# A change to a kernel

A Trainium2 kernel in raw Bass. Each change is traced through the code before it is run; then its result is given, and at the end why.

## The inputs

From the reference program:

~~~python
D_MODEL = 1024
BATCH = 1
SEQ = 256
DEPTH = 2
HEAD_DIM = 64
POOL_WINDOWS = (2, 4, 8, 16)
POOL_GROUPS = 4
POOL_GROUP_DIM = 64
POOL_WIDTH = POOL_GROUPS * POOL_GROUP_DIM
DIFF_HEADS = 4
DIFF_V_DIM = 2 * HEAD_DIM
DIFF_QK_WIDTH = DIFF_HEADS * 2 * HEAD_DIM
DIFF_WIDTH = DIFF_HEADS * DIFF_V_DIM
SB_HEADS = 4
SB_WIDTH = SB_HEADS * HEAD_DIM
FOX_HEADS = 4
FOX_WIDTH = FOX_HEADS * HEAD_DIM
N_BRANCHES = 4
BRANCH_WIDTHS = (POOL_WIDTH, DIFF_WIDTH, SB_WIDTH, FOX_WIDTH)
MIX_WIDTH = POOL_WIDTH + DIFF_WIDTH + SB_WIDTH + FOX_WIDTH
IN_SPLITS = (POOL_WIDTH,
             DIFF_QK_WIDTH, DIFF_QK_WIDTH, DIFF_WIDTH,
             SB_WIDTH, SB_WIDTH, SB_WIDTH,
             FOX_WIDTH, FOX_WIDTH, FOX_WIDTH, FOX_HEADS,
             N_BRANCHES * D_MODEL)
D_IN = sum(IN_SPLITS)
D_FF = -(-(8 * D_MODEL) // (3 * 256)) * 256
Q_BLOCK = 128
ROPE_THETA = 10000.0
NORM_EPS = 1e-6
kernel_name = 'hybrid_gated_parallel_mixers'
_drawn_inputs = setup_inputs
def setup_inputs(seed: int = 0) -> dict:
    key = jax.random.key(seed)
    ks = jax.random.split(key, 22)
    branch_row_scale = jnp.concatenate(
        [jnp.full((w,), w ** -0.5, jnp.float32) for w in BRANCH_WIDTHS])[:, None]
    return {
        'x': _normal(ks[0], (BATCH, SEQ, D_MODEL), 1.0),
        'attn_norm': 1.0 + _normal(ks[1], (DEPTH, D_MODEL), 0.02),
        'ffn_norm': 1.0 + _normal(ks[2], (DEPTH, D_MODEL), 0.02),
        'w_in': _normal(ks[3], (DEPTH, D_MODEL, D_IN), D_MODEL ** -0.5),
        'b_gate': _normal(ks[4], (DEPTH, N_BRANCHES, D_MODEL), 0.1),
        'b_forget': 3.0 + _normal(ks[5], (DEPTH, FOX_HEADS), 0.5),
        'pool_w': _normal(ks[6], (DEPTH, POOL_GROUPS, POOL_GROUP_DIM, POOL_GROUP_DIM), POOL_GROUP_DIM ** -0.5),
        'pool_scale': 1.0 + _normal(ks[7], (DEPTH, POOL_WIDTH), 0.02),
        'diff_q_norm': 1.0 + _normal(ks[8], (DEPTH, HEAD_DIM), 0.02),
        'diff_k_norm': 1.0 + _normal(ks[9], (DEPTH, HEAD_DIM), 0.02),
        'diff_subln': 1.0 + _normal(ks[10], (DEPTH, DIFF_V_DIM), 0.02),
        'lam_q1': _normal(ks[11], (DEPTH, HEAD_DIM), 0.1),
        'lam_k1': _normal(ks[12], (DEPTH, HEAD_DIM), 0.1),
        'lam_q2': _normal(ks[13], (DEPTH, HEAD_DIM), 0.1),
        'lam_k2': _normal(ks[14], (DEPTH, HEAD_DIM), 0.1),
        'fox_q_norm': 1.0 + _normal(ks[15], (DEPTH, HEAD_DIM), 0.02),
        'fox_k_norm': 1.0 + _normal(ks[16], (DEPTH, HEAD_DIM), 0.02),
        'w_branch': _normal(ks[17], (DEPTH, MIX_WIDTH, D_MODEL), 1.0) * branch_row_scale,
        'w_out': _normal(ks[18], (DEPTH, D_MODEL, D_MODEL), D_MODEL ** -0.5),
        'w_ffn_up': _normal(ks[19], (DEPTH, D_MODEL, 2 * D_FF), D_MODEL ** -0.5),
        'w_ffn_down': _normal(ks[20], (DEPTH, D_FF, D_MODEL), D_FF ** -0.5),
    }
def setup_inputs(seed=0):
    import zlib
    import numpy as np
    out = dict(_drawn_inputs(seed))
    spreads = {}
    factors = {'ffn_norm': 3.148,
     'pool_scale': 4.962,
     'diff_q_norm': 5.343,
     'diff_k_norm': 5.142,
     'diff_subln': 5.259,
     'lam_q1': 2.732,
     'lam_q2': 2.81,
     'lam_k2': 2.675,
     'fox_q_norm': 8.0,
     'fox_k_norm': 8.0}
    for name, (base, spread) in spreads.items():
        noise = np.random.default_rng([zlib.crc32(name.encode()), seed]).standard_normal(out[name].shape)
        drawn = base * np.exp(spread * noise) if base else spread * noise
        out[name] = __import__('jax').numpy.asarray(drawn.astype(out[name].dtype))
    for name, factor in factors.items():
        out[name] = (out[name] * factor).astype(out[name].dtype)
    return out
~~~

## The kernel

This version passes the check below. Parts that the changes do not touch are left out, as marked.

~~~python
import math
from contextlib import ExitStack
import numpy as np
import concourse.bass as bass
from concourse import mybir
F32 = mybir.dt.float32
F32R = mybir.dt.float32r
BF16 = mybir.dt.bfloat16
I32 = mybir.dt.int32
ALU = mybir.AluOpType
ACT = mybir.ActivationFunctionType
AX_X = mybir.AxisListType.X
P = 128
TT = 2
SEQ = TT * P
DEPTH = 2
D = 1024
KD = D // P
HD = 64
# ... lines 20 to 23 left out
OFF = dict(u=0, dq=256, dk=768, dv=1280, sq=1792, sv=2304, fk=2816, f=3328, gate=3332)
REACH = 144
LINE = 2048
# ... lines 27 to 29 left out
ITEMS = [
    ("dq", "w_in", [(OFF["dq"], 512)], KD),
# ... lines 32 to 34 left out
    ("fkfv", "w_in", [(OFF["fk"], 512)], KD),
# ... lines 36 to 38 left out
ITEMS += [(("gate", g), "w_in", [(OFF["gate"] + g * NC, NC)], KD) for g in range(8)]
# ... lines 40 to 75 left out
GROUPS = {FIRST["dq"]: 4, LAST[("out", 1)] - 3: 4, FIRST[("ffg", 0)]: 4, U - 4: 4}
# ... lines 77 to 80 left out
MASKS_AT = 12
AHEAD = 4
assert (OFF["gate"] + 8 * NC, U) == (7428, 144)
G0 = FIRST[("gate", 0)]
B0 = FIRST[("branch", 0, 0)]
O0 = FIRST[("out", 0)]
F0 = FIRST[("ffg", 0)]
JOBS = [("diff", h) for h in range(4)] + [("fox", p) for p in range(2)]
def timetable(*entries):
    table = {}
    for slot, stage, *args in entries:
        table.setdefault(slot, []).append((stage, *args))
    return table
MIXING_PE = [
# ... lines 95 to 102 stand in the diff
BIAS_AT = [G0 + 1 + 4 * g for g in range(8)]
PE_MID = {0: [("tr_norm", "attn", 1, 0), ("tr_norm", "attn", 1, 1)],
          F0 - 4: [("tr_norm", "ffn", 0, 0)],
          F0: [("tr_norm", "ffn", 1, 0), ("tr_norm", "ffn", 1, 1)]}
PE_NEXT = ("tr_norm", "attn", 0, 0)
QK_BANKS = {"dq": "TO", "dk": "AB"}
def stage_parts(stage, *args):
    if stage == "tr_norm":
        which, t, b = args
        return [((stage, which, t, b), "ABTO"[2 * t + b])]
    if stage == "tr_qk":
        return [((stage, args[0], t), QK_BANKS[args[0]][t]) for t in range(TT)]
    if stage == "tr_ss":
        return [((stage, t), "TO"[t]) for t in range(TT)]
    if stage in ("cum", "pool_a", "pool_b", "tr_forget"):
        return [((stage,), "T")]
    if stage in ("sb_scores", "sb_sums"):
        return [((stage, args[0]), "AB")]
    if stage == "sb_out":
        return [((stage, args[0]), "O")]
    if stage == "scores":
# ... lines 124 to 130 stand in the diff
STAGE_EVENTS = [e for e, _ in stage_parts(*PE_NEXT)]
for _u in range(U):
    for _s in PE_TIMETABLE.get(_u, []) + PE_MID.get(_u, []):
        STAGE_EVENTS += [e for e, _ in stage_parts(*_s)]
QUAD = 32
NQUAD = P // QUAD
FF_BLOCKS = [4] * NPAIR + [2]
FF_DONE = [FIRST[("ffu", _p)] + 4 for _p in range(NPAIR)] + [LAST["fflast"] + 1]
# ... lines 139 to 148 stand in the diff
for _s, _at in PROBS_AT.items():
    for _u, _way in zip(_at, ("probs_out", "probs_back")):
        SPREAD_AT.setdefault(_u, []).append((_s, _way))
for _p, _u in enumerate(FF_TURN):
    for _a in range(NQUAD):
        SPREAD_AT.setdefault(_u + AHEAD + _a, []).append((("act", _p), _a))
EARLY = [name for g, size in GROUPS.items() for name, last in LAST.items() if g <= last < g + size]
MIXING_ACT = [
    (4, "qk_norm", "dq"), (8, "ss"), (10, "ss_evac"), (11, "lambda_sums"), (14, "qk_norm", "dk"), (14, "sb_logs", 0),
    (14, "sb_split", 0), (16, "sb_weights", 0), (19, "svfq"), (20, "sb_logs", 1), (21, "sb_split", 1), (21, "sb_evac", 0),
# ... lines 159 to 168 stand in the diff
    (14, "qk_norm", "dk"), (14, "sb_mask", 0), (14, "sb_split", 0), (16, "turn", "dq"), (19, "sb_mask", 1),
    (20, "sb_split", 1), (22, "sb_evac", 0), (23, "qk_evac", "dq"), (24, "qk_evac", "dk"), (25, "sb_evac", 1),
    (25, "maxima", "diff", 0), (27, "softmax", "diff", 0), (27, "probs_turn", "diff", 0), (29, "pf"), (29, "fox_norm"),
    (29, "fox_forget"), (30, "maxima", "diff", 1), (32, "softmax", "diff", 1), (32, "probs_turn", "diff", 1), (32, "gate", 0),
# ... lines 173 to 183 stand in the diff
             (1, "norm_evac", "attn", 1, 0), (1, "norm_evac", "attn", 1, 1), (1, "squares", "attn", 1)]
    ffn = [(F0 - 3, "residual", "out", 0, 0), (F0 - 3, "gain", "ffn", 0, 0),
           (F0 - 3, "residual", "out", 0, 1), (F0 - 3, "gain", "ffn", 0, 1),
           (F0 - 1, "residual", "out", 1, 0), (F0 - 1, "gain", "ffn", 1, 0),
           (F0 - 1, "norm_evac", "ffn", 0, 0),
           (F0, "residual", "out", 1, 1), (F0, "gain", "ffn", 1, 1), (F0, "norm_evac", "ffn", 0, 1), (F0, "squares", "ffn", 0),
           (F0 + 1, "norm_evac", "ffn", 1, 0), (F0 + 1, "norm_evac", "ffn", 1, 1), (F0 + 1, "squares", "ffn", 1), (F0 + 2, "norm_ffn")]
    for p in range(NPAIR):
        ffn += [(FIRST[("ffu", p)], "ff_gate", p)]
    ffn += [(FF_DONE[NPAIR], "ff_gate", NPAIR)]
    for p, u in enumerate(FF_DONE):
        ffn += [(u, "ff_up", p), (FF_TURN[p], "act_turn", p), (FF_TURN[p] + 6, "act_evac", p)]
    ffn += [(U - 3, "residual", "down", 0, 0), (U - 3, "gain", "attn", 0, 0),
            (U - 3, "residual", "down", 0, 1), (U - 3, "gain", "attn", 0, 1),
# ... lines 198 to 202 left out
DVE_ORDER = evacuations(MIXING_DVE, *BRANCHES)
ACT_TIMETABLE, DVE_TIMETABLE = timetable(*ACT_ORDER), timetable(*DVE_ORDER)
def evac_events(order):
    out = []
    for _, *s in order:
        if s[0] == "norm_evac":
            out += [("norm", *s[1:])]
        elif s[0] == "pool_evac_b":
# ... lines 211 to 213 left out
        elif s[0] == "pv_evac" and s[1] == "fox":
            out += [("fox", s[2])]
        elif s[0] == "diff_evac":
            out += [("diff", s[1])]
        elif s[0] == "merged_evac":
# ... lines 219 to 250 left out
def build(nc, x, attn_norm, ffn_norm, w_in, b_gate, w_branch, w_out, w_ffn_up, w_ffn_down, consts, params, turned_x, out):
# ... lines 252 to 258 left out
    with ExitStack() as ctx:
# ... lines 260 to 270 left out
        def nth(semaphore, layer, event):
            order_in_layer = event_order[id(semaphore)]
            if layer == 0 and event in first_norm:
                return first_norm[event]
            return layer * len(order_in_layer) + order_in_layer[event] + more_in_first[id(semaphore)]
# ... lines 276 to 282 left out
        wide = sb("wide", [P, TT, 4 * D])
# ... lines 284 to 307 left out
        oT = [sb("oT_hi", [P, 10, SEQ], F32R, mixing, LINE), sb("oT_lo", [P, 10, SEQ], F32R, mixing, LINE)]
        queries = [sb(f"queries_{part}", [P, 4, SEQ], F32R, mixing, LINE) for part in ("hi", "lo")]
        keys = [sb(f"keys_{part}", [P, 4, SEQ], F32R, mixing) for part in ("hi", "lo")]
        qT = {"dq": queries, "dk": keys, "fq": queries, "fk": keys}
# ... lines 312 to 317 left out
        foxes = {"fq": fox_gained[:, :, 0:256], "fk": fox_gained[:, :, 256:512]}
# ... lines 319 to 322 left out
        forget_window = {(w, t): forget_rows[:, 8 * i + 4 * t:8 * i + 4 * t + P] for i, w in enumerate(("fq", "fk")) for t in range(TT)}
        forgets = {w: forget_rows[:, 8 * i:8 * i + P].rearrange("p (h r) -> p h r", h=4)[:, :, 0:8]
                   .rearrange("p h (t f) -> p t h f", t=TT) for i, w in enumerate(("fq", "fk"))}
        forgetsT = {"fq": queries[0][:, 2, :], "fk": keys[0][:, 2, :]}
# ... lines 327 to 331 left out
        probs_of = {"diff": [probs_diff[:, :]], "fox": [sb1[:, 0, :], sb1[:, 1, :]]}
# ... lines 333 to 340 left out
        def xn(which, t):
            at, width = {"dq": (2048, 512), "dk": (0, 512), "fq": (512, 256), "fk": (768, 256), "fox": (512, 512)}[which]
# ... lines 343 to 360 left out
        def turning(stage):
            kind = stage if isinstance(stage, str) else stage[0]
            blocks = FF_BLOCKS[stage[1]] if kind == "act" else 4
            return (*{"act": normed_place, "dq": unused, "diff": late, "merged": late}.get(kind, early), blocks)
        probs_turning = {**{("diff", h): wide[:, 0, 3072 + 384 * (h % 2):3456 + 384 * (h % 2)] for h in range(4)},
                         **{("fox", p): wide[:, 0, 3072:3840] for p in range(2)}}
        probs_spread = {**{("diff", h): wide[:, h % 2, 2048:2432] for h in range(4)},
                        ("fox", 0): wide[:, 1, 3072:3840], ("fox", 1): probs_room[:, 384:1152]}
        def probs_blocks(job):
            return probs_spread[job].rearrange("p (g i k q) -> p i k g q", g=NQUAD, i=1 if job[0] == "diff" else 2, k=3)
# ... lines 371 to 385 left out
        bank = {"A": bankAB[:, 0, :], "B": bankAB[:, 1, :], "T": bankT[:, :], "O": bankO[:, :]}
# ... lines 387 to 394 left out
        stage_done = signal("stage_done", STAGE_EVENTS, -2 * TT)
        lhs_hi = signal("lhs_hi", evac_events(ACT_ORDER), KD - 2 - 2 * TT)
        lhs_lo = signal("lhs_lo", evac_events(DVE_ORDER), KD - 2 * TT)
# ... lines 398 to 405 left out
        bias_loaded = [sem("bias_loaded0"), sem("bias_loaded1")]
# ... lines 407 to 410 left out
        squares = signal("squares", [(w, t) for w in ("dq", "dk", "fq", "fk") for t in range(TT)])
        normed = signal("normed", [(w, t) for w in ("dq", "dk", "fox") for t in range(TT)])
        rotated = signal("rotated", [(w, t) for w in ("dq", "dk", "fq", "fk") for t in range(TT)])
# ... lines 414 to 419 left out
        turned = [(w, t) for w in ("dq", "dk") for t in range(TT)] + ["fq", "fk"]
# ... lines 421 to 437 left out
        o_d_ready = signal("o_d_ready", range(4))
# ... lines 439 to 442 left out
        gate_ready = signal("gate_ready", [(g, t) for g in range(8) for t in range(TT)])
# ... lines 444 to 465 left out
        dram_probs = {(kind, h): nc.dram_tensor(f"probs_{kind}{h}", (NQUAD, QUAD, NQUAD, (1 if kind == "diff" else 2) * 96), F32, kind="Internal").ap()
# ... lines 467 to 491 left out
        def probs_from_dram(engine, layer, job):
            if job in (("diff", 2), ("diff", 3)):
                engine.wait_ge(probsT_ready, nth(probsT_ready, layer, job[1] - 2))
            if job == ("fox", 1):
                engine.wait_ge(stage_done, nth(stage_done, layer, ("pv", "diff", 3)))
# ... lines 497 to 505 left out
        def released_by(name, t):
            return {
                "dq": (normed, ("dq", t)), "pf": (u_ready, t), "dk": (normed, ("dk", t)), "ss": (ss_staged, t),
                "svfq": (squares, ("fq", t)), "fkfv": (squares, ("fk", t)), "dv": (v_ready, ("dv", t)),
                "gate": (gate_ready, (name[1], t)), "branch": (gated, (*name[1:], t)),
# ... lines 511 to 515 left out
        def _(sp):
# ... lines 517 to 531 left out
            def load_turned_x(e):
                part = slice(KD + e * 2 * SEQ, KD + (e + 1) * 2 * SEQ)
# ... lines 534 to 539 left out
            tiles = w_in[0, 2 * P:4 * P, OFF["dq"]:OFF["dq"] + NC].rearrange("(k p) n -> k p n", p=P)
# ... lines 541 to 600 left out
            for t, j in ((0, 0), (0, 1), (1, 0)):
                half = slice(j * NC, (j + 1) * NC)
# ... lines 603 to 608 left out
        def _(pool):
# ... lines 610 to 617 left out
            pool.memset(forgets["fk"][:, :, :, 0:2], 1.0).then_inc(fills_ready, 1)
# ... lines 619 to 622 left out
            for layer in range(DEPTH):
# ... lines 624 to 633 left out
                def rotate(which, t):
                    i = ("dq", "dk").index(which)
# ... lines 636 to 647 left out
                def fox_gain(which, t):
                    i = 2 + ("fq", "fk").index(which)
# ... lines 650 to 653 left out
                for which in ("dq", "dk"):
                    for t in range(TT):
                        rotate(which, t)
                for which in ("fq", "fk"):
# ... lines 658 to 676 left out
        def _(act):
# ... lines 678 to 690 left out
            def lhs_part(layer, event, dst, src, scale=None):
                ins = act.activation(dst, src, ACT.Copy) if scale is None else act.activation(dst, src, ACT.Copy, scale=scale)
                ins.then_inc(lhs_hi, 1)
# ... lines 694 to 703 left out
            def norm_evac(layer, which, t, b):
                act.wait_ge(stage_done, nth(stage_done, layer, ("tr_norm", which, t, b)))
                lhs_part(layer, ("norm", which, t, b), hT[0][:, 4 * b:4 * b + 4, t * P:(t + 1) * P],
# ... lines 707 to 711 left out
            def fox_staged(layer, which, item, c0, values):
                at = 256 * ("fq", "fk").index(which)
# ... lines 714 to 720 left out
            def qk_norm(layer, which):
                if which == "dk":
                    act.wait_ge(stage_done, nth(stage_done, layer, ("tr_ss", 1)))
# ... lines 724 to 735 left out
            def qk_evac(layer, which):
                if which in TURN_AT:
                    wait_spread(act, layer, which)
                for t in range(TT):
                    if which in TURN_AT:
                        src = spread_columns(which, t, (0, 4))
                    else:
                        act.wait_ge(stage_done, nth(stage_done, layer, ("tr_qk", which, t)))
                        src = bank[QK_BANKS[which][t]].rearrange("p (h g q) -> p h g q", h=4, g=NQUAD)
                    act.activation(by_quads(qT[which][0], (0, 4), t), src, ACT.Copy).then_inc(qkT_hi, 1)
            def pool_evac_a(layer):
                act.wait_ge(stage_done, nth(stage_done, layer, ("pool_a",)))
                act.activation(pooledT, bank["T"].rearrange("p (n q) -> p n q", n=2), ACT.Copy).then_inc(pooled, 1)
            def pool_evac_b(layer):
                act.wait_ge(stage_done, nth(stage_done, layer, ("pool_b",)))
                for pr in range(2):
                    lhs_part(layer, ("pool", pr), oT[0][:, pr, :], bank["T"][:, pr * SEQ:(pr + 1) * SEQ], psc[:, pr:pr + 1])
# ... lines 753 to 758 left out
            def ss_evac(layer):
                for t in range(TT):
                    act.wait_ge(stage_done, nth(stage_done, layer, ("tr_ss", t)))
# ... lines 762 to 774 left out
            def sb_logs(layer, pair):
                act.wait_ge(stage_done, nth(stage_done, layer, ("sb_scores", pair)))
# ... lines 777 to 784 left out
            def sb_weights(layer, pair):
                act.wait_ge(stage_done, nth(stage_done, layer, ("sb_sums", pair)))
                act.activation(sb1[:, :, :], bankAB[:, :, 0:384], ACT.Exp).then_inc(sb_w, 1)
            def sb_evac(layer, pair):
                act.wait_ge(stage_done, nth(stage_done, layer, ("sb_out", pair)))
                lhs_part(layer, ("sb", pair), oT[0][:, 6 + pair, :], bank["O"][:, 0:SEQ])
# ... lines 791 to 793 left out
            def fkfv(layer):
                fox_staged(layer, "fk", "fkfv", 0, v_f)
            def fox_evac(layer, which):
                wait_spread(act, layer, "fox")
                at = 2 * ("fq", "fk").index(which)
# ... lines 799 to 801 left out
            def forget_evac(layer):
                act.wait_ge(stage_done, nth(stage_done, layer, ("tr_forget",)))
                act.activation(forgetsT["fq"], bank["T"][:, 0:SEQ], ACT.Copy)
                act.activation(forgetsT["fk"], bank["T"][:, SEQ:2 * SEQ], ACT.Copy).then_inc(forgetsT_ready, 1)
            def softmax(layer, kind, h):
                act.wait_ge(maxed, nth(maxed, layer, (kind, h)))
                if (kind, h) != jobs[0]:
                    act.wait_ge(probs_ready, nth(probs_ready, layer, jobs[jobs.index((kind, h)) - 1]))
                for b, m in (("A", 0), ("B", 1)):
                    act.activation(expd[:, m, P:P + SEQ], bank[b][:, P:P + SEQ], ACT.Exp, bias=nmx[:, m:m + 1],
                                   accum_out=den[:, m:m + 1])
                    last = act.activation(expd[:, m, 0:P], bank[b][:, 0:P], ACT.Exp, bias=nmx[:, 2 + m:3 + m],
                                          accum_out=den[:, 2 + m:3 + m])
                last.then_inc(exped, 1)
            def probs_evac(layer, kind, h):
                wait_probs(act, layer, (kind, h))
                if layer or h >= 2:
                    act.wait_ge(stage_done, nth(stage_done, layer, ("pv", "diff", h - 2)) if h >= 2 else
                                nth(stage_done, layer - 1, ("pv", "fox", 1)))
                act.activation(probsT[:, h % 2, :].rearrange("p (k g q) -> p k g q", k=3, g=NQUAD), probs_blocks((kind, h))[:, 0, :, :, :],
                               ACT.Copy).then_inc(probsT_ready, 1)
# ... lines 823 to 829 stand in the diff
            def sigmoid(layer, n, t):
                act.wait_ge(gate_ready, nth(gate_ready, layer, (2 * n + 1, t)))
                g = wide[:, t, n * D:(n + 1) * D]
                act.activation(g, g, ACT.Sigmoid).then_inc(gate_open, 1)
            def merged_evac(layer, j):
                for t in range(TT):
                    act.wait_ge(stage_done, nth(stage_done, layer, ("tr_merged", j, t)))
                    lhs_part(layer, ("merged", j, t), hT[0][:, 4 * j:4 * j + 4, t * P:(t + 1) * P],
                             bank[("AB", "TO")[j][t]].rearrange("p (k q) -> p k q", k=4))
            def ff_gate(layer, p):
                item, width = (("ffg", p), NC) if p < NPAIR else ("fflast", 256)
                if p == 0:
                    act.wait_ge(y_ready["ffn"], nth(y_ready["ffn"], layer, "y"))
                for t in range(TT):
                    wait_item(act, layer, item, t)
# ... lines 845 to 848 left out
            def act_evac(layer, p):
                wait_spread(act, layer, ("act", p))
                for t in range(TT):
                    lhs_part(layer, ("act", p, t), by_quads(aT[0], act_blocks(p), t), spread_columns(("act", p), t, (0, FF_BLOCKS[p])))
            def nothing(*_):
                pass
            stages = dict(residual=nothing, gain=nothing, squares=row_squares, norm_ffn=nothing, norm_evac=norm_evac,
                          qk_norm=qk_norm, lambda_sums=lambda_sums, lambdas=nothing, pf=pf, sb_split=sb_split, maxima=nothing,
                          sb_mask=nothing, fox_norm=nothing,
                          fox_forget=fox_forget, qk_evac=qk_evac, cum_evac=nothing, pool_evac_a=pool_evac_a,
                          pool_evac_b=pool_evac_b, ss=ss, ss_evac=ss_evac, sb_logs=sb_logs, svfq=svfq,
                          sb_weights=sb_weights, sb_evac=sb_evac, forget_evac=forget_evac, fox_evac=fox_evac, fkfv=fkfv, dv=dv,
                          softmax=softmax, probs_evac=probs_evac, pv_evac=pv_evac, diff_norm=nothing,
                          diff_evac=diff_evac, gate=nothing, sigmoid=sigmoid, branch=nothing,
                          merged_evac=merged_evac, ff_gate=ff_gate, ff_up=nothing, turn=nothing, probs_turn=nothing, act_turn=nothing, act_evac=act_evac)
# ... lines 864 to 866 left out
            act.dma_start(raw[:, 0, 0, :], w_in[0, 0:P, OFF["dq"]:OFF["dq"] + NC]).then_inc(first_tile_loaded[0], 16)
            act.dma_start(raw[:, 0, 1, :], w_in[0, P:2 * P, OFF["dq"]:OFF["dq"] + NC]).then_inc(raw_loaded[0], 16)
# ... lines 869 to 882 left out
            for g in range(DEPTH * U):
                layer, u = divmod(g, U)
                for stage, *args in ACT_TIMETABLE.get(u, ()):
                    if g < 2 and stage in ("norm_evac", "gain", "squares") or (stage, *args) == NORM_AHEAD:
                        continue
                    stages[stage](layer, *args)
# ... lines 889 to 900 left out
        def _(vec):
# ... lines 902 to 911 left out
            def lhs_rest(layer, event, dst, src, high, scale=None):
                vec.wait_ge(lhs_hi, nth(lhs_hi, layer, event))
                if scale is None:
                    ins = vec.tensor_tensor(dst, src, high.bitcast(F32), ALU.subtract)
                else:
                    ins = vec.scalar_tensor_tensor(out=dst, in0=src, scalar=scale, in1=high.bitcast(F32),
                                                   op0=ALU.mult, op1=ALU.subtract)
                ins.then_inc(lhs_lo, 1)
# ... lines 920 to 946 left out
            def gain(layer, which, t, j):
                if layer == DEPTH:
                    return
                half = slice(j * NC, (j + 1) * NC)
# ... lines 951 to 962 left out
            def norm_evac(layer, which, t, b):
                lhs_rest(layer, ("norm", which, t, b), hT[1][:, 4 * b:4 * b + 4, t * P:(t + 1) * P],
                         bank["ABTO"[2 * t + b]].rearrange("p (k q) -> p k q", k=4),
                         hT[0][:, 4 * b:4 * b + 4, t * P:(t + 1) * P])
            def head_sums(layer, which):
                for t in range(TT):
                    vec.wait_ge(squares, nth(squares, layer, ("fk" if which == "fox" else which, t)))
# ... lines 970 to 978 left out
            def head_norm(layer, which):
                heads, n = 8, TT * 8
                if which != "dq":
# ... lines 982 to 987 left out
                rsqrt(n + TT if which == "dq" else n)
# ... lines 989 to 993 left out
                if which == "dq":
# ... lines 995 to 1027 left out
            def cum_evac(layer):
                vec.wait_ge(stage_done, nth(stage_done, layer, ("cum",)))
                cumulated = bank["T"][:, 0:8].rearrange("p (t h) -> p t h", t=TT)
# ... lines 1031 to 1035 left out
                vec.tensor_scalar(forgets["fk"][:, :, :, 2:4], forgets["fq"][:, :, :, 0:2], -1.0, None, ALU.mult) \
                    .then_inc(forget_out, 1)
            def pool_evac_b(layer):
                vec.wait_ge(lhs_hi, nth(lhs_hi, layer, ("pool", 1)))
                for pr in range(2):
                    lhs_rest(layer, ("pool", pr), oT[1][:, pr, :], bank["T"][:, pr * SEQ:(pr + 1) * SEQ], oT[0][:, pr, :],
# ... lines 1042 to 1059 left out
            def fox_evac(layer, which):
                vec.wait_ge(qkT_hi, nth(qkT_hi, layer, which))
                at = 2 * ("fq", "fk").index(which)
                for t in range(TT):
                    high, low = (by_quads(part, (0, 2), t) for part in qT[which])
                    last = vec.tensor_tensor(low, spread_columns("fox", t, (at, at + 2)), high.bitcast(F32), ALU.subtract)
# ... lines 1066 to 1075 left out
            def sb_evac(layer, pair):
                lhs_rest(layer, ("sb", pair), oT[1][:, 6 + pair, :], bank["O"][:, 0:SEQ], oT[0][:, 6 + pair, :])
            def maxima(layer, kind, h):
                vec.wait_ge(stage_done, nth(stage_done, layer, ("scores", kind, h)))
# ... lines 1080 to 1084 left out
            def softmax(layer, kind, h):
# ... lines 1086 to 1092 left out
                if kind == "diff":
# ... lines 1094 to 1097 left out
                        .then_inc(vec_step, 1)
                    vec.wait_ge(vec_step, count_step())
                    vec.scalar_tensor_tensor(out=probs_diff[:, P:P + SEQ], in0=expd[:, 1, P:P + SEQ], scalar=r[:, 1:2],
                                             in1=probs_diff[:, P:P + SEQ], op0=ALU.mult, op1=ALU.add)
                    last = vec.scalar_tensor_tensor(out=probs_diff[:, 0:P], in0=expd[:, 1, 0:P], scalar=r[:, 3:4],
                                                    in1=probs_diff[:, 0:P], op0=ALU.mult, op1=ALU.add)
                else:
                    for i in range(2):
                        vec.tensor_scalar(probs_of["fox"][i][:, P:P + SEQ], expd[:, i, P:P + SEQ], r[:, i:i + 1], None, ALU.mult)
                        last = vec.tensor_scalar(probs_of["fox"][i][:, 0:P], expd[:, i, 0:P],
                                                 r[:, 2 + i:3 + i], None, ALU.mult)
                last.then_inc(probs_ready, 1)
            def pv_evac(layer, kind, h):
                if kind == "diff":
                    vec.wait_ge(stage_done, nth(stage_done, layer, ("pv", kind, h)))
# ... lines 1113 to 1119 stand in the diff
                    ins = vec.reduce_sum(m_[:, 4 * t:4 * t + 4], scratch(t, TA).rearrange("p (h d) -> p h d", h=4), AX_X)
                ins.then_inc(vec_step, 1)
                vec.wait_ge(vec_step, count_step())
                vec.tensor_scalar(m_[:, 0:8], m_[:, 0:8], 1.0 / P, EPS, ALU.mult, ALU.add).then_inc(vec_step, 1)
                vec.wait_ge(vec_step, count_step())
                rsqrt(8)
                for t in range(TT):
                    last = vec.tensor_tensor(o_d[:, t, :, :], o_d[:, t, :, :],
                                             y_[:, 4 * t:4 * t + 4].unsqueeze(2).broadcast_to([P, 4, P]), ALU.mult)
                last.then_inc(o_normed, 1)
            def diff_evac(layer, t):
                vec.wait_ge(lhs_hi, nth(lhs_hi, layer, ("diff", t)))
                src = spread_columns("diff", t, (0, 4))
                high, low = (by_quads(part, (2, 6), t) for part in oT)
                for k in range(4):
                    last = vec.scalar_tensor_tensor(out=low[:, k, :, :], in0=src[:, k, :, :], scalar=gsub,
                                                    in1=high[:, k, :, :].bitcast(F32), op0=ALU.mult, op1=ALU.subtract)
                last.then_inc(lhs_lo, 1)
            def gate(layer, g):
                if g == 1:
                    vec.wait_ge(rotated, nth(rotated, layer, ("fk", 1)))
                if g == 6:
                    vec.wait_ge(probs_out, 16 * nth(probs_out, layer, ("fox", 1)))
                if g == 2:
                    vec.wait_ge(qkT_ready, nth(qkT_ready, layer, "fk"))
                for t in range(TT):
                    wait_item(vec, layer, ("gate", g), t)
                    vec.wait_ge(bias_loaded[g % 2], 16 * (4 * layer + g // 2 + 1))
                    vec.scalar_tensor_tensor(out=wide[:, t, g * NC:(g + 1) * NC], in0=item_bank(layer, ITEM_AT[("gate", g)], t),
                                             scalar=y_attn[:, t:t + 1], in1=bias[:, g % 2, :], op0=ALU.mult,
                                             op1=ALU.add).then_inc(gate_ready, 1)
            def branch(layer, j, n):
                for t in range(TT):
                    wait_item(vec, layer, ("branch", j, n), t)
                    vec.wait_ge(gate_open, nth(gate_open, layer, (n, t)))
                    g = wide[:, t, n * D + j * NC:n * D + (j + 1) * NC]
                    vec.tensor_tensor(g, item_bank(layer, ITEM_AT[("branch", j, n)], t), g, ALU.mult).then_inc(gated, 1)
            def merged_evac(layer, j):
                for t in range(TT):
                    lhs_rest(layer, ("merged", j, t), hT[1][:, 4 * j:4 * j + 4, t * P:(t + 1) * P],
# ... lines 1160 to 1183 left out
            def turn(layer, stage):
                if stage == "dq":
                    turn_blocks(layer, stage, *(rotated, ("dq", 1)), lambda t: xn("dq", t))
                elif stage == "fox":
                    turn_blocks(layer, stage, *(rotated, ("fk", 1)), lambda t: fox_gained[:, t, :])
                elif stage == "diff":
                    turn_blocks(layer, stage, *(o_normed, "normed"), lambda t: o_d[:, t, :, :].rearrange("p h d -> p (h d)"))
            def probs_turn(layer, kind, h):
                vec.wait_ge(probs_ready, nth(probs_ready, layer, (kind, h)))
                if (kind, h) not in jobs[:2]:
                    vec.wait_ge(probs_out, 16 * nth(probs_out, layer, jobs[jobs.index((kind, h)) - (2 if kind == "diff" else 1)]))
# ... lines 1195 to 1203 left out
            def act_evac(layer, p):
                for t in range(TT):
                    lhs_rest(layer, ("act", p, t), by_quads(aT[1], act_blocks(p), t),
# ... lines 1207 to 1209 left out
            stages = dict(qk_sums=qk_sums, row_mean=row_mean, residual=residual, gain=gain, squares=nothing, norm_ffn=norm_ffn, norm_evac=norm_evac,
                          qk_norm=qk_norm, lambda_sums=lambda_sums, lambdas=lambdas, pf=pf_items, sb_split=sb_split, maxima=maxima,
                          fox_forget=fox_forget, qk_evac=qk_evac, cum_evac=cum_evac, pool_evac_a=nothing,
                          pool_evac_b=pool_evac_b, ss=nothing, ss_evac=ss_evac, sb_logs=nothing, svfq=nothing,
                          sb_mask=sb_mask, fox_norm=fox_norm,
                          sb_weights=nothing, sb_evac=sb_evac, forget_evac=nothing, fox_evac=fox_evac, fkfv=nothing, dv=nothing,
                          softmax=softmax, probs_evac=nothing, pv_evac=pv_evac, diff_norm=diff_norm,
                          diff_evac=diff_evac, gate=gate, sigmoid=nothing, branch=branch,
                          merged_evac=merged_evac, ff_gate=ff_gate, ff_up=ff_up, turn=turn, probs_turn=probs_turn, act_turn=act_turn, act_evac=act_evac)
            vec.memset(warm[:, :], 0.0).then_inc(warm_ready, 1)
            def first_lo(k):
# ... lines 1221 to 1224 left out
                vec.scalar_tensor_tensor(out=hT[1][:, k, :], in0=first_x[:, k, :], scalar=first_gain[:, k:k + 1],
                                         in1=hT[0][:, k, :].bitcast(F32), op0=ALU.mult, op1=ALU.subtract).then_inc(lhs_lo, 1)
# ... lines 1227 to 1235 left out
            for g in range(DEPTH * U):
# ... lines 1237 to 1245 left out
                for stage, *args in DVE_TIMETABLE.get(u, ()):
                    if g < 2 and stage in ("norm_evac", "gain") or (stage, *args) == NORM_AHEAD:
                        continue
                    ahead = stage == "gain" and args[0] == "attn" and u > F0
                    behind = stage == "residual" and args[0] == "down" and u == 0
                    stages[stage](layer + ahead - behind, *args)
# ... lines 1252 to 1264 left out
        def _(pe):
            identity = c("ident")
            last_read = {b: None for b in "ABTO"}
            def take(banks, *freed):
                for b in banks:
                    if last_read[b] is not None:
                        sig, layer, event = last_read[b]
                        pe.wait_ge(sig, nth(sig, layer, event))
                    last_read[b] = freed
# ... lines 1274 to 1277 left out
            def product_pair(halves, start, stop):
                for a_part, b_part in ((0, 0), (0, 1), (1, 0)):
                    for dst, a, b in halves:
# ... lines 1281 to 1283 left out
            def tr_norm(layer, which, t, b):
                pe.wait_ge(hn_ready[which], nth(hn_ready[which], layer, (t, b)))
                name = "ABTO"[2 * t + b]
                take(name, lhs_lo, layer, ("norm", which, t, b))
                for k in range(4):
                    ins = pe.transpose(bank[name][:, k * P:(k + 1) * P], hn(t)[:, (4 * b + k) * P:(4 * b + k + 1) * P], identity)
                ins.then_inc(stage_done, 1)
            def tr_qk(layer, which):
                for t in range(TT):
                    pe.wait_ge(rotated, nth(rotated, layer, (which, t)))
                    name = QK_BANKS[which][t]
                    take(name, qkT_ready, layer, (which, t))
                    for k in range(4):
                        ins = pe.transpose(bank[name][:, k * P:(k + 1) * P], xn(which, t)[:, k * P:(k + 1) * P], identity)
                    ins.then_inc(stage_done, 1)
            def tr_forget(layer):
                pe.wait_ge(forget_out, nth(forget_out, layer, "aug"))
                take("T", forgetsT_ready, layer, "both")
                for i, which in enumerate(("fq", "fk")):
                    for t in range(TT):
                        at = i * SEQ + t * P
                        ins = pe.transpose(bank["T"][:, at:at + P], forget_window[which, t], identity)
                ins.then_inc(stage_done, 1)
            def tr_ss(layer):
                for t in range(TT):
                    pe.wait_ge(ss_staged, nth(ss_staged, layer, t))
                    take("TO"[t], sT_ready, layer, t)
                    for k in range(4):
                        ins = pe.transpose(bank["TO"[t]][:, k * P:(k + 1) * P], scratch(t, SQ)[:, k * P:(k + 1) * P], identity)
                    ins.then_inc(stage_done, 1)
            def cum(layer):
                pe.wait_ge(forget_out, nth(forget_out, layer, "softplus"))
                take("T", forget_out, layer, "aug")
                sp = fg[:, 4, :]
                pe.matmul(bank["T"][:, 0:8], c("minus_upto"), sp, start=True, stop=False, skip_group_check=True)
                ins = pe.matmul(bank["T"][:, 4:8], c("minus_ones"), sp[:, 0:4], start=False, stop=True, skip_group_check=True)
                ins.then_inc(stage_done, 1)
            def pool_a(layer):
# ... lines 1322 to 1324 left out
                take("T", pooled, layer, "pooled")
                for g in range(4):
                    r, at = (g % 2) * HD, (g // 2) * SEQ
                    pe.matmul(bank["T"][r:r + HD, at:at + REACH], pool_u[0][:, g * HD:(g + 1) * HD], c(f"band0_{g}"),
                              start=(g < 2), stop=False, skip_group_check=True)
                    ins = pe.matmul(bank["T"][r:r + HD, at + P:at + SEQ], pool_u[1][:, g * HD:(g + 1) * HD], c(f"band1_{g}"),
                                    start=False, stop=True, skip_group_check=True)
                ins.then_inc(stage_done, 1)
            def pool_b(layer):
                pe.wait_ge(pooled, nth(pooled, layer, "pooled"))
                take("T", lhs_lo, layer, ("pool", 1))
                for pr in range(2):
                    ins = pe.matmul(bank["T"][:, pr * SEQ:(pr + 1) * SEQ], poolw[:, pr, :], pooledT[:, pr, :],
                                    start=(pr == 0), stop=True, skip_group_check=True)
                ins.then_inc(stage_done, 1)
            def sb_scores(layer, pair):
# ... lines 1341 to 1343 left out
                take("AB", sb_w, layer, pair)
                rows = [slice(i * HD, (i + 1) * HD) for i in range(2)]
# ... lines 1346 to 1353 left out
                ins.then_inc(stage_done, 1)
            def sb_sums(layer, pair):
# ... lines 1356 to 1363 left out
                ins.then_inc(stage_done, 1)
            def sb_out(layer, pair):
                pe.wait_ge(sb_w, nth(sb_w, layer, pair))
                pe.wait_ge(v_ready, nth(v_ready, layer, ("sv", 1)))
                take("O", lhs_lo, layer, ("sb", pair))
                for i in range(2):
                    r, h = i * HD, 2 * pair + i
                    pe.matmul(bank["O"][r:r + HD, 0:SEQ], v_s[:, 0, h * HD:(h + 1) * HD], sb1[:, i, 0:SEQ],
                              start=True, stop=False, skip_group_check=True)
                    ins = pe.matmul(bank["O"][r:r + HD, P:SEQ], v_s[:, 1, h * HD:(h + 1) * HD], sb1[:, i, SEQ:SEQ + P],
                                    start=False, stop=True, skip_group_check=True)
                ins.then_inc(stage_done, 1)
            def scores(layer, kind, h):
                pe.wait_ge(masks_ready, 1)
                q, k = ("dq", "dk") if kind == "diff" else ("fq", "fk")
                for event in (("dq", 1), ("dk", 1)) if kind == "diff" else ("fq", "fk"):
# ... lines 1380 to 1382 left out
                take("AB", exped, layer, (kind, h))
                rows = [slice(i * HD, (i + 1) * HD) for i in range(2)]
# ... lines 1385 to 1388 left out
                if kind == "fox":
                    four = [slice(32 * n, 32 * n + 4) for n in (2 * h, 2 * h + 1)]
                    for i, r in enumerate(four):
                        pe.matmul(bank["AB"[i]][:, P:P + SEQ], forgetsT["fq"][r, P:SEQ], forgetsT["fk"][r, :],
                                  start=False, stop=False, skip_group_check=True)
                    for i, r in enumerate(four):
                        pe.matmul(bank["AB"[i]][:, 0:P], forgetsT["fq"][r, 0:P], forgetsT["fk"][r, 0:P],
# ... lines 1396 to 1399 left out
                    ins = pe.matmul(diagonal, masks[:, 0, :], masks[:, 1:2, :].broadcast_to([P, 2, P]),
                                    start=False, stop=True, skip_group_check=True)
                ins.then_inc(stage_done, 1)
            def pv(layer, kind, h):
                if kind == "diff":
                    pe.wait_ge(probsT_ready, nth(probsT_ready, layer, h))
                    pe.wait_ge(v_ready, nth(v_ready, layer, ("dv", 1)))
                    take("O", o_d_ready, layer, h)
                    v = [v_d[:, t, h * P:(h + 1) * P] for t in range(TT)]
                    o = bank["O"]
                    pe.matmul(o[:, 0:P], probsT[:, h % 2, 0:P], v[0], start=True, stop=False, skip_group_check=True)
                    pe.matmul(o[:, P:SEQ], probsT[:, h % 2, P:SEQ], v[0], start=False, stop=False, skip_group_check=True)
                    ins = pe.matmul(o[:, P:SEQ], probsT[:, h % 2, SEQ:SEQ + P], v[1], start=False, stop=True, skip_group_check=True)
                else:
# ... lines 1414 to 1421 stand in the diff
                        ins = pe.matmul(o[:, P:SEQ], v_f[:, 1, v], blocks[:, i, 2, :, :], start=False, stop=True,
                                        skip_group_check=True)
                ins.then_inc(stage_done, 1)
            def tr_merged(layer, j):
                for t in range(TT):
                    pe.wait_ge(merged_ready, nth(merged_ready, layer, (j, t)))
                    name = ("AB", "TO")[j][t]
                    take(name, lhs_lo, layer, ("merged", j, t))
                    for k in range(4):
                        ins = pe.transpose(bank[name][:, k * P:(k + 1) * P], merged(t)[:, (4 * j + k) * P:(4 * j + k + 1) * P], identity)
                    ins.then_inc(stage_done, 1)
            stages = dict(tr_norm=tr_norm, tr_qk=tr_qk, tr_forget=tr_forget, tr_ss=tr_ss, cum=cum, pool_a=pool_a, pool_b=pool_b,
                          sb_scores=sb_scores, sb_sums=sb_sums, sb_out=sb_out, scores=scores, pv=pv,
                          tr_merged=tr_merged)
            def lhs_of(name, k, t):
                kind = name if isinstance(name, str) else name[0]
                if kind == "branch":
                    event = (("pool", k) if k < 2 else ("diff", t) if k < 6 else ("sb", k - 6) if k < 8 else ("fox", k - 8))
                    return oT, event
# ... lines 1441 to 1451 left out
            def wait_low(layer, event):
                if nth(lhs_lo, layer, event) > reached["low"]:
                    reached["low"] = nth(lhs_lo, layer, event)
                    pe.wait_ge(lhs_lo, nth(lhs_lo, layer, event))
# ... lines 1456 to 1489 left out
            def first_unit(u):
# ... lines 1491 to 1502 left out
                def low(k):
                    pe.wait_ge(lhs_lo, k + 1)
# ... lines 1505 to 1529 left out
            for layer in range(DEPTH):
                u = 0 if layer else GROUPS[0]
                while u < U:
                    if layer == 0 and u == FIRST["dk"]:
                        pe.wait_ge(consts_loaded, 16)
                    for stage, *args in PE_TIMETABLE.get(u, ()):
                        stages[stage](layer, *args)
# ... lines 1537 to 1540 left out
                    else:
# ... lines 1542 to 1545 left out
                        for stage, *args in PE_MID.get(u, ()):
                            stages[stage](layer, *args)
# ... lines 1548 to 1558 left out
            for q in range(2):
                columns = slice(q * NC // 2, (q + 1) * NC // 2)
                take("AB"[q], lhs_lo, DEPTH - 1, ("act", NPAIR, 1))
# ... lines 1562 to 1583 left out
def turned_input(inputs):
    x = np.asarray(inputs["x"], dtype=np.float32)[0]
    gain = np.asarray(inputs["attn_norm"], dtype=np.float32)[0].reshape(KD, P).T
    tiles = x.T.reshape(KD, P, SEQ).transpose(1, 0, 2).reshape(P, KD * SEQ)
    return np.ascontiguousarray(np.concatenate([gain, tiles], axis=1))
def kernel(**inputs):
# ... lines 1590 to 1592 left out
    arrays, args = {}, []
    for name in _INS:
        a = np.ascontiguousarray(inputs[name])
        arrays[f"in_{name}_dram"] = a
        args.append(nc.dram_tensor(f"in_{name}_dram", a.shape, mybir.dt.from_np(a.dtype), kind="ExternalInput").ap())
    consts = np.concatenate(list(constant_blocks().values()), axis=1)
    arrays["consts_dram"] = consts
    args.append(nc.dram_tensor("consts_dram", consts.shape, F32, kind="ExternalInput").ap())
    arrays["params_dram"] = parameter_block(inputs)
    args.append(nc.dram_tensor("params_dram", arrays["params_dram"].shape, F32, kind="ExternalInput").ap())
    arrays["turned_x_dram"] = turned_input(inputs)
    args.append(nc.dram_tensor("turned_x_dram", arrays["turned_x_dram"].shape, F32, kind="ExternalInput").ap())
    args.append(nc.dram_tensor("out_dram", (1, SEQ, D), F32, kind="ExternalOutput").ap())
    build(nc, *args)
    r = _run(nc, [arrays], core_ids=[0])
    return r.results[0]["out_dram"]
~~~

## The check

Each version is built for the chip and then run in the instruction-level simulator with its race detector on. The run must end, and the outputs must be finite and agree with the reference within bounds. A version can fail by a data race, a semaphore race, a deadlock, NaN or inf, wrong values, a read of memory that it has not written, or a refusal by the build. The simulator fills memory that was never written with NaN and refuses most reads of bytes that still belong to an earlier tile.

## Change 1, to the kernel above

~~~diff
--- before.py
+++ after.py
@@ -95,8 +95,8 @@
     (9, "tr_ss"), (14, "sb_scores", 0), (18, "sb_sums", 0), (20, "sb_out", 0), (20, "sb_scores", 1), (23, "sb_sums", 1),
     (24, "tr_qk", "dk"), (25, "sb_out", 1), (25, "scores", "diff", 0), (30, "scores", "diff", 1), (35, "cum"),
     (35, "scores", "diff", 2), (35, "pv", "diff", 0), (37, "scores", "diff", 3), (37, "tr_forget"), (42, "pv", "diff", 1),
-    (42, "scores", "fox", 0), (47, "pv", "diff", 2), (47, "scores", "fox", 1), (47, "pool_a"), (47, "pv", "diff", 3),
-    (50, "pool_b"), (50, "pv", "fox", 0), (56, "pv", "fox", 1), (68, "tr_merged", 0), (73, "tr_merged", 1)]
+    (42, "scores", "fox", 0), (42, "pv", "diff", 2), (45, "pv", "diff", 3), (45, "pool_a"), (47, "scores", "fox", 1),
+    (47, "pool_b"), (56, "pv", "fox", 0), (56, "pv", "fox", 1), (68, "tr_merged", 0), (73, "tr_merged", 1)]
 _PE = [(0, "tr_norm", "attn", 0, 1)] + MIXING_PE + [(F0, "tr_norm", "ffn", 0, 1)]
 _PE.sort(key=lambda e: e[0])
 PE_TIMETABLE = timetable(*_PE)
@@ -124,7 +124,7 @@
         kind, h = args
         return [((stage, kind, h), "AB")]
     if stage == "pv":
-        return [((stage, *args), "O")]
+        return [((stage, *args), "T" if args == ["fox", 1] else "O")]
     if stage == "tr_merged":
         return [((stage, args[0], t), ("AB", "TO")[args[0]][t]) for t in range(TT)]
     raise ValueError(stage)
@@ -139,10 +139,10 @@
 FF_TURN = [_u + 1 for _u in FF_DONE[:-1]] + [FF_DONE[-1] + 4]
 TURN_AT = {"dq": 16, "fox": 33, "diff": 48}
 SPREAD_AT = {}
-ROWS_AT = {"dq": (20, 20), "fox": (37, 38), "diff": (53, 54)}
+ROWS_AT = {"dq": (20, 20), "fox": (36, 37), "diff": (50, 51)}
 BY_DRAM = tuple(ROWS_AT)
-PROBS_AT = {("diff", 0): (31, 33), ("diff", 1): (36, 39), ("diff", 2): (40, 42), ("diff", 3): (43, 45), ("fox", 0): (45, 47),
-            ("fox", 1): (52, 52)}
+PROBS_AT = {("diff", 0): (31, 32), ("diff", 1): (35, 36), ("diff", 2): (40, 41), ("diff", 3): (42, 43), ("fox", 0): (45, 47),
+            ("fox", 1): (51, 52)}
 for _s, _at in ROWS_AT.items():
     for _u, _way in zip(_at, ("out", "back")):
         SPREAD_AT.setdefault(_u, []).append((_s, _way))
@@ -159,10 +159,10 @@
     (21, "fkfv"), (22, "sb_weights", 1), (23, "qk_evac", "dq"), (24, "qk_evac", "dk"), (25, "sb_evac", 1), (25, "dv"),
     (27, "softmax", "diff", 0), (30, "pf"), (30, "fox_forget"), (32, "softmax", "diff", 1), (34, "probs_evac", "diff", 0),
     (36, "softmax", "diff", 2), (37, "forget_evac"), (38, "softmax", "diff", 3), (39, "fox_evac", "fq"),
-    (39, "fox_evac", "fk"), (41, "probs_evac", "diff", 1), (42, "softmax", "fox", 0), (46, "probs_evac", "diff", 2),
-    (46, "probs_evac", "diff", 3), (46, "sigmoid", 0, 0), (48, "softmax", "fox", 1), (48, "pool_evac_a"),
-    (48, "sigmoid", 0, 1), (48, "sigmoid", 1, 0), (48, "sigmoid", 1, 1), (49, "pool_evac_b"), (50, "pv_evac", "fox", 0),
-    (53, "sigmoid", 2, 1), (53, "sigmoid", 2, 0), (55, "diff_evac", 1), (55, "diff_evac", 0), (56, "pv_evac", "fox", 1),
+    (39, "fox_evac", "fk"), (41, "probs_evac", "diff", 1), (42, "probs_evac", "diff", 2), (42, "softmax", "fox", 0),
+    (44, "probs_evac", "diff", 3), (46, "pool_evac_a"), (46, "sigmoid", 0, 0), (48, "softmax", "fox", 1),
+    (48, "sigmoid", 0, 1), (48, "sigmoid", 1, 0), (48, "sigmoid", 1, 1), (49, "pool_evac_b"), (53, "sigmoid", 2, 1),
+    (53, "sigmoid", 2, 0), (55, "diff_evac", 1), (55, "diff_evac", 0), (56, "pv_evac", "fox", 0), (56, "pv_evac", "fox", 1),
     (60, "sigmoid", 3, 0), (61, "sigmoid", 3, 1), (69, "merged_evac", 0), (72, "merged_evac", 1)]
 MIXING_DVE = [
     (3, "qk_sums", "dq"), (5, "row_mean"), (5, "qk_norm", "dq"), (7, "lambda_sums"), (7, "ss_evac"), (10, "lambdas"),
@@ -173,11 +173,11 @@
     (32, "cum_evac"), (33, "maxima", "diff", 2), (33, "turn", "fox"), (36, "pv_evac", "diff", 0), (36, "gate", 1),
     (37, "softmax", "diff", 2), (37, "probs_turn", "diff", 2), (37, "maxima", "diff", 3), (39, "softmax", "diff", 3),
     (39, "probs_turn", "diff", 3), (39, "fox_evac", "fq"), (39, "fox_evac", "fk"), (40, "gate", 2), (41, "pv_evac", "diff", 1),
-    (41, "maxima", "fox", 0), (41, "softmax", "fox", 0), (41, "probs_turn", "fox", 0), (44, "gate", 3),
-    (47, "pv_evac", "diff", 2), (47, "maxima", "fox", 1), (47, "pv_evac", "diff", 3), (48, "softmax", "fox", 1),
-    (48, "probs_turn", "fox", 1), (49, "diff_norm"), (49, "turn", "diff"), (49, "gate", 4), (49, "pool_evac_b"),
-    (51, "pv_evac", "fox", 0), (52, "gate", 5), (55, "diff_evac", 1), (55, "diff_evac", 0), (56, "gate", 6),
-    (57, "pv_evac", "fox", 1), (60, "gate", 7), (69, "merged_evac", 0), (71, "merged_evac", 1)]
+    (41, "maxima", "fox", 0), (41, "pv_evac", "diff", 2), (41, "softmax", "fox", 0), (41, "probs_turn", "fox", 0),
+    (44, "gate", 3), (45, "pv_evac", "diff", 3), (46, "diff_norm"), (46, "turn", "diff"), (47, "maxima", "fox", 1),
+    (48, "softmax", "fox", 1), (48, "probs_turn", "fox", 1), (49, "gate", 4), (49, "pool_evac_b"), (52, "gate", 5),
+    (55, "diff_evac", 1), (55, "diff_evac", 0), (56, "gate", 6), (57, "pv_evac", "fox", 0), (57, "pv_evac", "fox", 1),
+    (60, "gate", 7), (69, "merged_evac", 0), (71, "merged_evac", 1)]
 def evacuations(mixing, *branches):
     norms = [(0, "residual", "down", 1, 1), (0, "gain", "attn", 1, 1),
              (0, "norm_evac", "attn", 0, 0), (0, "norm_evac", "attn", 0, 1), (0, "squares", "attn", 0),
@@ -823,7 +823,7 @@
             def pv_evac(layer, kind, h):
                 if kind == "fox":
                     act.wait_ge(stage_done, nth(stage_done, layer, ("pv", kind, h)))
-                    lhs_part(layer, ("fox", h), oT[0][:, 8 + h, :], bank["O"][:, 0:SEQ])
+                    lhs_part(layer, ("fox", h), oT[0][:, 8 + h, :], bank["OT"[h]][:, 0:SEQ])
             def diff_evac(layer, t):
                 wait_spread(act, layer, "diff")
                 lhs_part(layer, ("diff", t), by_quads(oT[0], (2, 6), t), spread_columns("diff", t, (0, 4)), gsub)
@@ -1113,7 +1113,7 @@
                     vec.tensor_copy(o_d[:, :, h, :], bank["O"][:, 0:SEQ].rearrange("p (t d) -> p t d", t=TT)) \
                         .then_inc(o_d_ready, 1)
                 else:
-                    lhs_rest(layer, ("fox", h), oT[1][:, 8 + h, :], bank["O"][:, 0:SEQ], oT[0][:, 8 + h, :])
+                    lhs_rest(layer, ("fox", h), oT[1][:, 8 + h, :], bank["OT"[h]][:, 0:SEQ], oT[0][:, 8 + h, :])
             def diff_norm(layer):
                 vec.wait_ge(o_sq, nth(o_sq, layer, "squares"))
                 for t in range(TT):
@@ -1414,8 +1414,8 @@
                     wait_probs(pe, layer, (kind, h))
                     blocks = probs_blocks((kind, h))
                     pe.wait_ge(v_ready, nth(v_ready, layer, ("fv", 1)))
-                    take("O", lhs_lo, layer, ("fox", h))
-                    halves = [(bank["O"][i * HD:(i + 1) * HD, :], slice((2 * h + i) * HD, (2 * h + i + 1) * HD)) for i in range(2)]
+                    take("OT"[h], lhs_lo, layer, ("fox", h))
+                    halves = [(bank["OT"[h]][i * HD:(i + 1) * HD, :], slice((2 * h + i) * HD, (2 * h + i + 1) * HD)) for i in range(2)]
                     for i, (o, v) in enumerate(halves):
                         pe.matmul(o[:, 0:SEQ], v_f[:, 0, v], blocks[:, i, 0:2, :, :], start=True, stop=False, skip_group_check=True)
                     for i, (o, v) in enumerate(halves):
~~~

### Trace

1. The diff, hunk by hunk.
- PE table: `pv diff 2` moves 47→42, `pv diff 3` 47→45, `pool_a` 47→45, `pool_b` 50→47 and `pv fox 0` 50→56.
- `stage_parts`: the bank named for pv of fox 1 is meant to become T.
- `ROWS_AT` and `PROBS_AT`: the DRAM bounces are issued earlier.
- `MIXING_ACT`: `probs_evac` 2 and 3 and `pool_evac_a` move earlier. `pv_evac fox 0` moves 50→56, after the two `diff_evac`.
- `MIXING_DVE`: `pv_evac diff 2` and `3`, `diff_norm` and `turn diff` move earlier. `pv_evac fox 0` moves 51→57, after `gate 6` at 56.
- ACT `pv_evac`, DVE `pv_evac` and PE `pv`: fox h uses `bank["OT"[h]]`, so fox 0 stays in O and fox 1 goes to T.

2. `stage_parts(stage, *args)` receives a tuple, and `args == ["fox", 1]` compares it with a list. The test is always False, so the function still says O. Does that matter? The printed consumer is `STAGE_EVENTS += [e for e, _ in stage_parts(*_s)]`, which drops the bank. The real bank comes from `bank["OT"[h]]` in `halves`. Any use of the name in left-out lines cannot be seen; on the printed lines it has no effect.

3. Bank T. The order on PE is `tr_forget` (37), `pool_a` (45), `pool_b` (47), `pv fox 1` (56), `tr_merged 1` with t=0 (73).
- `pool_a` waits on `forgetsT_ready`, which ACT posts at 37.
- `pool_b` waits on `pooled`, posted by ACT at 46.
- `pv fox 1` waits through `take` on `lhs_lo` of ("pool", 1), posted by DVE at 49.
- `tr_merged` waits on `lhs_lo` ("fox", 1). T is handed over correctly.

Both fox halves start with `start=True` on partitions 0-63 and 64-127. These are different quadrants, so neither clears the other's bits.

4. Bank O. `pv diff 2` waits on `o_d_ready` of diff 1 (DVE 41), and `pv diff 3` on diff 2 (also DVE 41). `pv fox 0` waits on diff 3 (DVE 45). `tr_merged 1` with t=1 waits on `lhs_lo` ("fox", 0). No O tile is overwritten early.

5. Does the slot 41-42 knot deadlock?
- DVE: `maxima fox 0`, then `pv_evac diff 2`, then `softmax fox 0`.
- PE at 42: `pv diff 1`, `scores fox 0`, `pv diff 2`.
- ACT: `probs_evac diff 1`, `probs_evac diff 2`, `softmax fox 0`.

`scores fox 0` takes AB after `exped` of diff 3, posted by ACT at 38. `pv diff 2` needs `probsT_ready` 2, which ACT posts after the bounce issued at 40 and 41 and after `pv diff 0`. `probs_back` for diff 2 waits on `probsT_ready` of diff 0, ACT slot 34. Every edge points backwards in the tables, so no cycle appears here.

6. Diff 3 and fox 0 bounce. `probs_evac diff 3` (ACT 44) needs the read-back at 43 and `pv diff 1`. `probs_turn fox 0` waits on `probs_out` of diff 3, issued at 42. `probs_turn fox 1` waits on `probs_out` of fox 0, issued at 45. At slot 51 the rows of diff come back first, then fox 1 goes out and back. `probs_from_dram` for fox 1 waits on `pv diff 3`, PE slot 45. These close.

7. `diff_norm` and `turn diff` now precede `softmax fox 1`. The buffer called `late`, and the body of `turn_blocks`, are left out, so whether that buffer shares bytes with something fox 1 uses stays open and carries no weight.

8. Counts. `stage_done`, `lhs_hi` and `lhs_lo` are numbered from the same tables that drive the engines. ACT runs pool, diff 1, diff 0, fox 0, fox 1, and DVE's lhs evacuations follow the same order. The numbers move together.

9. Who holds the probabilities of fox 0? `("fox", 0): wide[:, 1, 3072:3840]`. PE reads these bytes itself, in `pe.matmul(o[:, 0:SEQ], v_f[:, 0, v], blocks[:, i, 0:2, :, :], ...)`. No evacuation copies them first, so they must survive until PE has done `pv fox 0`.

10. Who writes those bytes next? `gate(layer, g)` writes `wide[:, t, g * NC:(g + 1) * NC]` with NC = 512, since eight gates cover four times 1024 columns. For g = 6 and t = 1 the target is `wide[:, 1, 3072:3584]`, 512 of the 768 columns. In the view `(g i k q)` one g spans 192 columns, so quadrants g = 0 and 1 and most of g = 2 are overwritten, in every block.

11. In the kernel before, DVE ran `(51, "pv_evac", "fox", 0)` before `(56, "gate", 6)`. That evacuation waits on `lhs_hi` ("fox", 0), which ACT posts after `stage_done` of `pv fox 0`. It stood between the matmul reads and the gate's write. Now `(56, "gate", 6)` comes first and `(57, "pv_evac", "fox", 0)` second, so that edge is gone. The question is whether another wait replaces it.

12. Waits in `gate` for g = 6:
- `probs_out` of fox 1: a DRAM write from `wide[:, 0, 3072:3840]`, the other t. Its chain reaches back to DVE `softmax fox 1`, not to `pv fox 0`.
- `wait_item(vec, layer, ("gate", 6), t)`: the item's own product. Gate evacuations at 32, 36, 40 fit seven w_in items of four units before G0 = 28, so gate 6 is units 52 to 55.
- `bias_loaded[0]`: a DMA of the bias.

PE runs `for stage, *args in PE_TIMETABLE.get(u, ())` before the products of unit u, and `pv fox 0` stands at 56. Unit 55 therefore finishes ahead of `pv fox 0`, and completing gate 6 says nothing about it. The body of `wait_item` is left out, but an item's completion cannot imply a stage later in PE's stream.

13. Do DVE's earlier instructions bring the edge? `diff_evac 1` and `0` wait on `lhs_hi` ("diff", t). ACT posts those at 55, before its own `pv_evac fox 0` at 56. `gate 5` and `softmax fox 1` are earlier still. In the other direction, `pv` waits on `probs`, `v_ready` and `take("O", ...)` of diff 3; none names `gate_ready`. The Trainium skill's architecture page says engines run independently unless a semaphore stands between them, and that unsynced access to the same memory is a hazard.

14. Trip by trip in layer 0: PE finishes unit 55; DVE may write `wide[:, 1, 3072:3584]` at once while PE starts `pv fox 0` on the same columns. Layer 1 repeats it. `gate 7` at DVE 60 writes 3584:4096 after `pv_evac fox 0`, so it is ordered. Fox 1 is read from `probs_room[:, 384:1152]`, which no gate touches.

15. Weighing. The unordered pair, DVE's `gate 6` write against PE's `pv fox 0` reads, exists on every schedule. Wrong values could follow, since gate data may replace probabilities, but the race detector should meet the pair first. The list comparison is harmless in the printed code. The forecast is a data race on `wide[:, 1, 3072:3584]`.

Verdict before the run: it fails with a data race (chance of passing: 4 in 100).

### Result

The version failed with a data race.

~~~text
RaceCondition: Single-core race (core 0)
WRITE(wide) without proper synchronization with prior op READ(wide) which is PE instruction #909, but this WRITE is only synchronized with PE instructions through #908.
Prior Instruction I-5562 :  PE Matmult wait:S[o_d_ready]>=4 out=[dt.float32@bankO_set:[[512, 64], [1, 256]]] in=[dt.float32@wide_set+7168:[[8192, 128], [32, 2], [192, 4], [1, 32]], dt.float32@v_f_set:[[512, 128], [1, 64]]] start_tensor_calc=True stop_tensor_calc=False tile_size=(128, 64) tile_position=(0, 0) 
Current Instruction I-3144 : DVE TensorScalarPtr wait:S[bias_loaded0]>=64 out=[dt.float32@wide_set+7168:[[8192, 128], [1, 512]]] in=[dt.float32@bulk_set+1536:[[2048, 128], [1, 512]], dt.float32@y_attn_set+1:[[2, 128], [1, 1]], dt.float32@bias_set:[[1024, 128], [1, 512]]] op0=AluOpType.mult reverse0=False op1=AluOpType.add reverse1=False apply_transpose=False is_tensor_scalar_addr=False is_scalar_tensor_tensor=True is_tensor_tensor_scan=False negate_second_output=False  update:S[gate_ready]++1
~~~

## Trying a fix

Steps 9 to 12 found it: the prior READ is PE #909, the first matmul of `pv fox 0`, and the current WRITE is DVE's `gate 6` for t = 1. Offset 7168 is 4096 + 3072, and `bias_loaded0` at 64 marks layer 0. The gate needs a wait for `pv fox 0`.

~~~diff
--- before.py
+++ after.py
@@ -1141,4 +1141,5 @@
                 if g == 6:
                     vec.wait_ge(probs_out, 16 * nth(probs_out, layer, ("fox", 1)))
+                    vec.wait_ge(stage_done, nth(stage_done, layer, ("pv", "fox", 0)))
                 if g == 2:
                     vec.wait_ge(qkT_ready, nth(qkT_ready, layer, "fk"))
~~~

The increment of `stage_done` sits on the last matmul of `pv fox 0`, so both halves of the reads end before `gate 6` writes, and `gate 7` follows on DVE. PE reaches that stage before unit 56 and needs only `gate 5` or earlier evacuations, so no cycle is visible. No count changes, and the new table order stays. The left-out bodies of the turns and row bounces, and layer 1, could still hide a second fault. Chance of passing: 87 in 100.

The patched version passed the check.

The run confirms that the wait removes the race and builds no deadlock in either layer; it was not run on a chip. The patch cures the fault and keeps the new tables. It stands before the loop over t, so the t = 0 write, which needs no such order, waits too. Putting DVE's `pv_evac fox 0` ahead of `gate 6` would also serve, untested. The forecast's "needs only `gate 5` or earlier evacuations" is false: `pv fox 0` also has `wait_probs(pe, layer, (kind, h))`. What PE needs in its units rests on left-out lines.

## Why change 1 failed

The deciding rule is the message's own: a write must be synchronized with the prior read. Before the change, DVE's `pv_evac fox 0` stood ahead of `gate 6`, and its `lhs_rest` wait protected the matmul's input as well as its output. The Trainium skill's architecture page calls unsynced access by independent engines a real hazard, so a chip would be exposed too (not run); gate values could replace probabilities.

The trace in hindsight. The trace's forecast was right. Steps 9 to 13 decided it, naming the pair, the columns and the lost edge.

Step 6 is false in "At slot 51 ... fox 1 goes out and back": `("fox", 1): (51, 52)` sends it out at 51 and back at 52. Step 5 is false in "Every edge points backwards in the tables": `(41, "maxima", "fox", 0)` and `(41, "pv_evac", "diff", 2)` on DVE wait for PE stages at slot 42; that no cycle arises is shown by the patched version's pass. Step 10 is too broad in "most of g = 2 are overwritten, in every block": 512 - 384 leaves 128 of 192 columns, so in g = 2 the two blocks i = 1, k = 1 and 2 survive.

Step 14 guessed that `probs_room` is outside the gates' bytes, and step 12 guessed the `probs_out` chain; those lines are left out. "through #908" settles that no hidden wait covered the read. The patched version's pass settles steps 2 and 7 for the simulator. The failing run stopped in layer 0; the patched version ran both layers.

To carry over. When an evacuation moves later on its engine, check which buffers its wait also protected, inputs of the matmul included, and whether a later write on that engine now comes before it.
